# A change to a kernel

A Trainium2 kernel in Tile for eight cores. Each change is traced through the code before it is run; then its result is given, and at the end why.

## The inputs

From the reference program:

~~~python
D_MODEL = 1024
BATCH = 1
SEQ = 512
DEPTH = 2
N_META = 16
C_CONV = D_MODEL
CONV_K = 31
HEAD_DIM = 64
N_HEADS = D_MODEL // (2 * HEAD_DIM)
V_DIM = 2 * HEAD_DIM
Q_W = N_HEADS * 2 * HEAD_DIM
K_W = N_HEADS * 2 * HEAD_DIM
V_W = N_HEADS * V_DIM
GATE_W = 2 * D_MODEL
N_IN = 2 * C_CONV + Q_W + K_W + V_W + GATE_W
SPLITS = (2 * C_CONV, 2 * C_CONV + Q_W, 2 * C_CONV + Q_W + K_W, 2 * C_CONV + Q_W + K_W + V_W)
D_FF = 4 * D_MODEL
ROPE_THETA = 10000.0
BLOCK_Q = 128
NORM_EPS = 1e-6
SUBLN_EPS = 1e-5
kernel_name = 'hybrid_conformer_conv_diff_attn_gated'
_drawn_inputs = setup_float32
def setup_float32(seed: int = 0) -> dict:
    key = jax.random.key(0)
    ks = jax.random.split(key, 20)
    f32 = jnp.float32
    nrm = lambda k, shape, s: jax.random.normal(k, shape, f32) * s
    return {
        'x': nrm(ks[0], (BATCH, SEQ, D_MODEL), 1.0),
        'meta_tokens': nrm(ks[1], (N_META, D_MODEL), 1.0),
        'norm_mix': 1.0 + nrm(ks[2], (DEPTH, D_MODEL), 0.02),
        'w_in': nrm(ks[3], (DEPTH, D_MODEL, N_IN), D_MODEL ** -0.5),
        'b_glu': nrm(ks[4], (DEPTH, 2 * C_CONV), 0.02),
        'conv_w': nrm(ks[5], (DEPTH, CONV_K, C_CONV), CONV_K ** -0.5),
        'conv_b': nrm(ks[6], (DEPTH, C_CONV), 0.02),
        'conv_ln_g': 1.0 + nrm(ks[7], (DEPTH, C_CONV), 0.02),
        'conv_ln_b': nrm(ks[8], (DEPTH, C_CONV), 0.02),
        'w_pw': nrm(ks[9], (DEPTH, C_CONV, D_MODEL), C_CONV ** -0.5),
        'b_pw': nrm(ks[10], (DEPTH, D_MODEL), 0.02),
        'q_norm': 1.0 + nrm(ks[11], (DEPTH, HEAD_DIM), 0.02),
        'k_norm': 1.0 + nrm(ks[12], (DEPTH, HEAD_DIM), 0.02),
        'lambdas': nrm(ks[13], (DEPTH, 4, HEAD_DIM), 0.1),
        'subln': 1.0 + nrm(ks[14], (DEPTH, V_DIM), 0.02),
        'w_o': nrm(ks[15], (DEPTH, D_MODEL, D_MODEL), D_MODEL ** -0.5),
        'norm_mlp': 1.0 + nrm(ks[16], (DEPTH, D_MODEL), 0.02),
        'w_up': nrm(ks[17], (DEPTH, D_MODEL, D_FF), D_MODEL ** -0.5),
        'w_down': nrm(ks[18], (DEPTH, D_FF, D_MODEL), 0.5 * D_FF ** -0.5),
    }
def setup_float32(seed=0):
    import zlib
    import numpy as np
    out = dict(_drawn_inputs(seed))
    spreads = {}
    factors = {'norm_mix': 2.897,
     'b_glu': 5.955,
     'conv_b': 3.32,
     'conv_ln_g': 5.775,
     'conv_ln_b': 6.531,
     'b_pw': 3.861,
     'q_norm': 5.998,
     'k_norm': 7.381,
     'subln': 5.524,
     'norm_mlp': 3.897}
    for name, (base, spread) in spreads.items():
        noise = np.random.default_rng([zlib.crc32(name.encode()), seed]).standard_normal(out[name].shape)
        drawn = base * np.exp(spread * noise) if base else spread * noise
        out[name] = __import__('jax').numpy.asarray(drawn.astype(out[name].dtype))
    for name, factor in factors.items():
        out[name] = (out[name] * factor).astype(out[name].dtype)
    return out
def setup_inputs():
    return {k: jnp.asarray(v).astype(jnp.bfloat16) for k, v in setup_float32(0).items()}
~~~

## The kernel

This version passes the check below. Parts that the changes do not touch are left out, as marked.

~~~python
import math
import ml_dtypes
import numpy as np
import concourse.bass as bass
from concourse import mybir
BF = mybir.dt.bfloat16
F32 = mybir.dt.float32
AF = mybir.ActivationFunctionType
OP = mybir.AluOpType
AX = mybir.AxisListType
ALL = ("core_a", "core_b", "hbm")
GROUPS = [list(range(8))]
DEPTH = 2
D = 1024
TOK = 528
META = 16
NCH = 2
NT = TOK // NCH
BLK = 88
NB = TOK // BLK
BPC = NB // NCH
# ... lines 22 to 26 left out
def input_shard_spec():
    return {
        "x": (None, None, ALL),
        "meta_tokens": (None, ALL),
        "norm_mix": (None, ALL),
        "norm_mlp": (None, ALL),
        "conv_w": (None, None, ALL),
        "conv_b": (None, ALL),
        "conv_ln_g": (None, ALL),
        "conv_ln_b": (None, ALL),
        "w_pw": (None, None, ALL),
        "b_pw": (None, ALL),
        "w_o": (None, None, ALL),
        "w_up": (None, None, ALL),
        "w_down": (None, ALL, None),
    }
def _bf(a):
    return np.asarray(a, dtype=np.float32).astype(ml_dtypes.bfloat16)
def _constants():
    p = np.arange(128)
    inv = 1.0 / (10000.0 ** (np.arange(0, 64, 2, dtype=np.float32) / 64.0))
    ang = np.arange(TOK, dtype=np.float32)[None, :] * inv.astype(np.float32)[p % 32][:, None]
    sign = np.where((p % 64) < 32, -1.0, 1.0)[:, None]
    cs = np.stack([np.cos(ang), np.sin(ang) * sign], axis=1).astype(np.float32)
    partner = (p // 64) * 64 + (p % 64 + 32) % 64
    rot = np.zeros((128, 128), np.float32)
    rot[partner, p] = 1.0
    blk = ((p[:, None] // 64) == (p[None, :] // 64)).astype(np.float32) / 64.0
    mask = np.zeros((128, 128), np.float32)
    q = np.arange(BLK)
    mask[:BLK, :BLK] = np.where(q[None, :] > q[:, None], NEG, 0.0)
    pk = np.concatenate(
        [
            np.eye(128, dtype=np.float32),
            blk,
# ... lines 62 to 89 stand in the diff
        tc.sbuf_pool(name="wts", bufs=1) as wp,
        tc.sbuf_pool(name="xch", bufs=1) as xp,
        tc.sbuf_pool(name="st", bufs=1) as sp,
        tc.sbuf_pool(name="wk", bufs=2) as wk,
        tc.psum_pool(name="acc", bufs=3) as pacc,
        tc.psum_pool(name="pair", bufs=2) as ppair,
        tc.psum_pool(name="tp", bufs=1) as ptp,
    ):
        def acc():
            return pacc.tile([128, 512], F32, name="acc")
        def pair():
            return ppair.tile([128, 2, 512], F32, name="pair")
# ... lines 102 to 181 stand in the diff
        nc.vector.memset(epsc[:, 2:3], SUB_EPS)
        ones8 = cp.tile([8, 2, 128], F32, name="ones8")
        nc.vector.memset(ones8[:, 0, :], 1.0)
        nc.vector.memset(ones8[:, 1, :], EPS / D)
        sel2 = cp.tile([128, 2, 2], BF, name="sel2")
        nc.vector.memset(sel2[:], 0.0)
        nc.vector.memset(sel2[:, 0, 0:1], 1.0)
# ... lines 189 to 221 stand in the diff
            nc.vector.tensor_tensor(
                out=lt[:],
                in0=cwt[:, l, :].rearrange("p (j c) -> p j c", j=4).unsqueeze(2).to_broadcast([32, 4, 4, 32]),
                in1=taps[:, 0:4].unsqueeze(1).unsqueeze(3).to_broadcast([32, 4, 4, 32]),
                op=OP.mult,
            )
            ps = acc()
            for j in range(4):
                nc.tensor.matmul(
                    ps[:, 8 * j : 8 * j + 8],
                    lt[:, j].rearrange("p t c -> p (t c)"),
                    taps[:, 4:12],
                    start=True,
                    stop=True,
                )
            w = cp.tile([128, 4, 8, 32], BF, name=f"wcv{l}")
            nc.vector.tensor_tensor(
                out=w[:],
                in0=ps[:, 0:32].rearrange("p (j m) -> p j m", j=4).unsqueeze(3).to_broadcast([128, 4, 8, 32]),
                in1=eye32.unsqueeze(1).unsqueeze(1).to_broadcast([128, 4, 8, 32]),
                op=OP.mult,
            )
            wcv.append(w)
        def xb(n, shape, dt=BF):
            return xp.tile(shape, dt, name=n)
        C = range(NCH)
        def per_chunk(n, shape, dt=BF):
            bufs = [xb(f"{n}{c}", shape, dt) for c in C]
            shared_bufs.extend(bufs)
            return {(l, c): bufs[c] for l in range(DEPTH) for c in C}
        shared_bufs = []
        e_u = per_chunk("eu", [128, 8, NT])
        aem = [xb(f"aem{c}", [128, 2, 8, NT]) for c in C]
        e_a = {(l, c): aem[c][:, 0] for l in range(DEPTH) for c in C}
        e_m = {(l, c): aem[c][:, 1] for l in range(DEPTH) for c in C}
        shared_bufs.extend(aem)
        e_v = per_chunk("ev", [128, 8, NT])
        e_d = per_chunk("ed", [128, 8, NT])
        s_u = per_chunk("su", [8, NT], F32)
        s_v = per_chunk("sv", [8, NT], F32)
        s_c = per_chunk("sc", [16, NT], F32)
        e_o = {
            c: aem[c][0:BLK].rearrange("p a r f -> p (a r f)")[:, 0 : BPC * D].rearrange(
                "p (b r f) -> p b r f", b=BPC, r=8
            )
            for c in C
        }
        shared = [t[:] for t in shared_bufs]
        n_sends = NCH * (8 * DEPTH + 2)
        with tc.collective(replica_groups=GROUPS, shared_outs=shared, sems=n_sends) as cc:
            free_sems = list(cc.sems)
            def send(dst, src, **pat):
                sem = free_sems.pop(0)
                inc = cc.remote_dma_broadcast_einops(dst, src, remote_sem=sem, **pat)
                cc.wait_inc(sem, inc, acquire=[dst])
            h = sp.tile([128, TOK], F32, name="h")
            padw = 31 + TOK
            abuf = [sp.tile([128, padw + 1], BF, name="abuf")] * DEPTH
            rep = [sp.tile([128, 4, 28 + TOK], BF, name="rep")] * DEPTH
            qkf = [sp.tile([128, 2, TOK], F32, name="qkf")] * DEPTH
            vtok = [sp.tile([BLK, NB, 128], BF, name="vtok")] * DEPTH
            nc.gpsimd.memset(abuf[0][:, 0:31], 0.0)
            def sl(c):
                return slice(c * NT, (c + 1) * NT)
# ... lines 286 to 299 stand in the diff
                nc.tensor.matmul(ps[0:1, 0:NT], onec[:], sq[:], start=True, stop=True)
# ... lines 301 to 306 stand in the diff
                ln = wk.tile([128, NT], F32, name="rln", tag="f1", bufs=6)
                nc.scalar.activation(out=ln[:], in_=ps[:, 0:NT], func=AF.Ln, scale=1.0 / D, bias=epsc[:, 0:1])
                r = wk.tile([128, NT], F32, name="rbc")
                nc.scalar.activation(out=r[:], in_=ln[:], func=AF.Exp, scale=scale_exp)
                return r
            def sigmoid_inplace(z, shape, tag, dt=BF):
                etag, ebufs = ("f1", 6) if len(shape) == 2 else ("f2", 4)
                e = wk.tile(shape, F32, name=f"sge{tag}", tag=etag, bufs=ebufs)
                nc.scalar.activation(out=e[:], in_=z, func=AF.Exp, scale=-1.0)
                nc.scalar.activation(out=e[:], in_=e[:], func=AF.Ln, bias=1.0)
                s = wk.tile(shape, dt, name=f"sgs{tag}")
                nc.scalar.activation(out=s[:], in_=e[:], func=AF.Exp, scale=-1.0)
                return s
            state = {}
            def proj(l, c, s, ps_ap, lo=False):
                srcs = [e_u[l, c]] + ([e_v[l, c]] if lo else [])
                for i, e in enumerate(srcs):
                    for k in range(8):
                        nc.tensor.matmul(
                            ps_ap,
                            win[l][:, s, k, :],
# ... lines 328 to 331 left out
            def stage_glu(l, c):
                r = rstd_bc(s_u[l, c], -0.5)
                state["r", l, c] = r
                pg = acc()
                proj(l, c, 1, pg[:, 0:NT])
                gz = wk.tile([128, NT], BF, name="gz", tag="b1", bufs=8)
                nc.vector.tensor_tensor(out=gz[:], in0=pg[:, 0:NT], in1=r[:], op=OP.mult)
                nc.vector.tensor_scalar(
                    out=gz[:], in0=gz[:], scalar1=col("b_glu", l, 1), scalar2=CLAMP, op0=OP.add, op1=OP.max
                )
                sg = sigmoid_inplace(gz[:], [128, NT], "g")
                pa = acc()
# ... lines 344 to 350 stand in the diff
                    in1=sg[:],
                    op0=OP.add,
                    op1=OP.mult,
                )
                x0, x1 = (0, 28 + NT) if c == 0 else (28 + NT, 28 + TOK)
                w = x1 - x0
                for jj in range(2):
                    pr = pair()
                    for u in range(2):
                        j = 2 * jj + u
                        for t in range(4):
                            nc.tensor.matmul(
                                pr[32 * t : 32 * t + 32, u, 0:w],
                                ident[:, 32 * j : 32 * j + 32],
                                abuf[l][:, x0 + t : x1 + t],
                                start=True,
                                stop=True,
                                tile_position=(0, 32 * t),
                            )
                    dst = rep[l][:, 2 * jj : 2 * jj + 2, x0:x1]
                    if jj == 0:
# ... lines 372 to 377 stand in the diff
                proj(l, c, 2, pqk[:, 0, 0:NT], lo=(l == 0))
                proj(l, c, 3, pqk[:, 1, 0:NT], lo=(l == 0))
                pin = pqk[:, :, 0:NT]
                qkb = wk.tile([128, 2, NT], F32, name="qkb", tag="f2", bufs=4)
                nc.scalar.activation(out=qkb[:], in_=pin, func=AF.Copy)
                sq = wk.tile([128, 2, NT], BF, name="qksq", tag="b2", bufs=3)
                nc.scalar.activation(out=sq[:], in_=pin, func=AF.Square)
                pv = acc()
                proj(l, c, 4, pv[:, 0:NT])
                vT = wk.tile([128, NT], BF, name="vT", tag="b1", bufs=8)
                nc.vector.tensor_tensor(out=vT[:], in0=pv[:, 0:NT], in1=r[:], op=OP.mult)
                prot = pair()
                pss = pair()
                for i in range(2):
                    nc.tensor.matmul(prot[:, i, 0:NT], rotm, qkb[:, i, :], start=True, stop=True)
                for i in range(2):
                    nc.tensor.matmul(pss[:, i, 0:NT], blk64, sq[:, i, :], start=True, stop=False)
                    nc.tensor.matmul(pss[:, i, 0:NT], ones8[:, 1, :], s_u[l, c][:], start=False, stop=True)
                rq = wk.tile([128, 2, NT], F32, name="rqk", tag="f2", bufs=4)
                nc.scalar.activation(out=rq[:], in_=pss[:, :, 0:NT], func=AF.Ln, bias=epsc[:, 1:2])
                nc.scalar.activation(out=rq[:], in_=rq[:], func=AF.Exp, scale=-0.5)
                t1 = wk.tile([128, 2, NT], F32, name="rt1", tag="f2", bufs=4)
                t2 = wk.tile([128, 2, NT], F32, name="rt2", tag="f2", bufs=4)
                for i, n in enumerate(("q_norm", "k_norm")):
                    nc.vector.scalar_tensor_tensor(
                        out=t1[:, i, :],
                        in0=qkb[:, i, :],
                        scalar=col(n, l),
                        in1=cs[:, 0, sl(c)],
                        op0=OP.mult,
                        op1=OP.mult,
                    )
                    nc.vector.scalar_tensor_tensor(
# ... lines 411 to 415 left out
                        op1=OP.mult,
                    )
                nc.vector.tensor_tensor(out=t1[:], in0=t1[:], in1=t2[:], op=OP.add)
                nc.vector.tensor_tensor(out=qkf[l][:, :, sl(c)], in0=t1[:], in1=rq[:], op=OP.mult)
                tv = tpt()
                for b in range(BPC):
                    nc.tensor.transpose(tv[0:BLK, 128 * b : 128 * b + 128], vT[:, BLK * b : BLK * b + BLK], ident)
                nc.vector.tensor_copy(
                    out=vtok[l][:, BPC * c : BPC * c + BPC, :],
                    in_=tv[0:BLK, 0 : 128 * BPC].rearrange("p (b e) -> p b e", b=BPC),
                )
            def stage_gates(l, c):
                r = state["r", l, c]
                gz = wk.tile([128, 2, NT], BF, name="gz2", tag="b2", bufs=3)
                for i in range(2):
                    pg = acc()
                    proj(l, c, 5 + i, pg[:, 0:NT])
                    nc.vector.tensor_tensor(out=gz[:, i, :], in0=pg[:, 0:NT], in1=r[:], op=OP.mult)
                nc.vector.tensor_scalar(out=gz[:], in0=gz[:], scalar1=CLAMP, scalar2=None, op0=OP.max)
                state["sg", l, c] = sigmoid_inplace(gz[:], [128, 2, NT], "ca")
            def stage_conv(l, c):
                pc = acc()
                for m in range(8):
                    for j in range(4):
                        nc.tensor.matmul(
                            pc[32 * j : 32 * j + 32, 0:NT],
                            wcv[l][:, j, m, :],
                            rep[l][:, j, c * NT + 4 * m : c * NT + 4 * m + NT],
                            start=(m == 0),
                            stop=(m == 7),
# ... lines 446 to 452 stand in the diff
                nc.tensor.matmul(ps[0:2, 0:NT], sel2[:, 0, :], cb[:], start=True, stop=False)
                nc.tensor.matmul(ps[0:2, 0:NT], sel2[:, 1, :], cq[:], start=False, stop=True)
                st = wk.tile([2, NT], F32, name="cst", tag="s1", bufs=3)
# ... lines 456 to 472 stand in the diff
                xh = wk.tile([128, NT], BF, name="lnxh", tag="b1", bufs=8)
                nc.vector.tensor_tensor(out=xh[:], in0=xc[:], in1=var[:], op=OP.mult)
                nc.vector.tensor_scalar(
                    out=xh[:], in0=xh[:], scalar1=col("conv_ln_g", l), scalar2=col("conv_ln_b", l), op0=OP.mult, op1=OP.add
                )
                xm = wk.tile([128, NT], BF, name="lnxm", tag="b1", bufs=8)
# ... lines 479 to 486 stand in the diff
                    i = c * BPC + bi
                    nk = BLK * (i + 1)
                    qs = slice(BLK * i, BLK * i + BLK)
                    n0 = min(nk, 440)
                    parts = [(0, n0)] + ([(n0, nk)] if nk > n0 else [])
                    tiles = []
                    for x0, x1 in parts:
                        ps = pair()
                        w = x1 - x0
                        view = ps[0:BLK, :, 0:w]
                        diag = x1 == nk
                        for cm in range(2):
                            hd = slice(64 * cm, 64 * cm + 64)
# ... lines 500 to 502 left out
                        if diag:
                            for cm in range(2):
                                nc.tensor.matmul(
                                    view[:, cm, w - BLK : w],
                                    ident[0:BLK, 0:BLK],
                                    maskb[0:BLK, 0:BLK],
# ... lines 509 to 511 left out
                        tiles.append((x0, x1, view))
                    np_ = len(tiles)
                    mx = wk.tile([BLK, 2, 2], F32, name="mx")
                    for pi, (x0, x1, view) in enumerate(tiles):
                        nc.vector.reduce_max(out=mx[:, pi, :], in_=view, axis=AX.X)
# ... lines 517 to 522 left out
                    for pi, (x0, x1, view) in enumerate(tiles):
                        for cm in range(2):
                            nc.scalar.activation(
# ... lines 526 to 528 left out
                                scale=0.125,
                                bias=nm[:, cm : cm + 1],
# ... lines 531 to 567 left out
                nc.scalar.activation(out=osq[:], in_=po[:, 0:NT], func=AF.Square)
                pm = acc()
                nc.tensor.matmul(pm[:, 0:NT], ones128, osq[:], start=True, stop=True)
                orr = wk.tile([128, NT], F32, name="orr", tag="f1", bufs=6)
                nc.scalar.activation(out=orr[:], in_=pm[:, 0:NT], func=AF.Ln, bias=epsc[:, 2:3])
                nc.scalar.activation(out=orr[:], in_=orr[:], func=AF.Exp, scale=-0.5)
                ma = wk.tile([128, NT], F32, name="ma")
                sg = state["sg", l, c]
                nc.vector.scalar_tensor_tensor(
                    out=ma[:], in0=po[:, 0:NT], scalar=subg[:, l : l + 1], in1=sg[:, 1, :], op0=OP.mult, op1=OP.mult
                )
                nc.vector.tensor_tensor(out=ma[:], in0=ma[:], in1=orr[:], op=OP.mult)
                state["ma", l, c] = ma
            def stage_pw(l, c):
                pp = acc()
                for k in range(8):
                    nc.tensor.matmul(pp[:, 0:NT], wpw[l][:, k, :], e_a[l, c][:, k, :], start=(k == 0), stop=(k == 7))
                sg, ma = state["sg", l, c], state["ma", l, c]
                mc = wk.tile([128, NT], F32, name="mc", tag="f1", bufs=6)
                nc.vector.scalar_tensor_tensor(
                    out=mc[:], in0=pp[:, 0:NT], scalar=col("b_pw", l), in1=sg[:, 0, :], op0=OP.add, op1=OP.mult
                )
                mb = wk.tile([128, NT], BF, name="mb", tag="b1", bufs=8)
                nc.vector.tensor_tensor(out=mb[:], in0=mc[:], in1=ma[:], op=OP.add)
                send(e_m[l, c], mb[:], repeat="R p f -> S p R f")
            def stage_wo(l, c):
                pp = acc()
                for k in range(8):
                    nc.tensor.matmul(pp[:, 0:NT], wo[l][:, k, :], e_m[l, c][:, k, :], start=(k == 0), stop=(k == 7))
                nc.vector.tensor_tensor(out=h[:, sl(c)], in0=pp[:, 0:NT], in1=h[:, sl(c)], op=OP.add)
# ... lines 598 to 603 stand in the diff
                        nc.tensor.matmul(
                            pp[:, 0:NT],
                            wup[l][:, k, 128 * m : 128 * m + 128],
                            e_v[l, c][:, k, :],
                            start=(k == 0),
# ... lines 609 to 615 stand in the diff
                    pp = pair()
                    for u in range(2):
                        for m in range(4):
                            o0 = 128 * (2 * j + u)
                            nc.tensor.matmul(
                                pp[:, u, 0:NT],
                                wdn[l][:, m, o0 : o0 + 128],
                                ff[:, m, :],
                                start=(m == 0),
# ... lines 625 to 634 stand in the diff
                for k in range(8):
                    nc.tensor.matmul(pp[:, 0:NT], ident, e_d[l, c][:, k, :], start=(k == 0), stop=(k == 7))
                t = wk.tile([128, NT], F32, name="dsum", tag="f1", bufs=6)
                nc.vector.tensor_tensor(out=t[:], in0=pp[:, 0:NT], in1=r2[:], op=OP.mult)
                if l + 1 < DEPTH:
                    nc.vector.tensor_tensor(out=h[:, sl(c)], in0=t[:], in1=h[:, sl(c)], op=OP.add)
                    norm_send(l + 1, c, "norm_mix", e_u[l + 1, c], s_u[l + 1, c])
                else:
                    ob = wk.tile([128, NT], BF, name="ob", tag="b1", bufs=8)
                    nc.vector.tensor_tensor(out=ob[:], in0=t[:], in1=h[:, sl(c)], op=OP.add)
                    tv = tpt()
                    for b in range(BPC):
                        nc.tensor.transpose(tv[0:BLK, 128 * b : 128 * b + 128], ob[:, BLK * b : BLK * b + BLK], ident)
                    os_ = wk.tile([BLK, BPC, 128], BF, name="os")
                    nc.vector.tensor_copy(
                        out=os_[:], in_=tv[0:BLK, 0 : 128 * BPC].rearrange("p (b e) -> p b e", b=BPC)
                    )
                    send(e_o[c], os_[:], repeat="R p b f -> S p b R f")
            def stage_out(c):
                if c == 0:
                    nc.sync.dma_start(
                        out=out[0, 0 : BLK - META, :], in_=e_o[0][META:BLK, 0, :, :].rearrange("p r f -> p (r f)")
# ... lines 657 to 659 left out
                    b0 = 0
                t0 = (c * BPC + b0) * BLK - META
                t1 = (c * BPC + BPC) * BLK - META
                nc.scalar.dma_start(
# ... lines 664 to 669 stand in the diff
                    nc.tensor.transpose(
# ... lines 671 to 695 stand in the diff
~~~

## The check

Each version is built for the chip and then run in the instruction-level simulator with its race detector on. The run must end, and the outputs must be finite and agree with the reference within bounds. A version can fail by a data race, a semaphore race, a deadlock, NaN or inf, wrong values, a read of memory that it has not written, or a refusal by the build. The simulator fills memory that was never written with NaN and refuses most reads of bytes that still belong to an earlier tile. Tile gives a tile its slot at its first write; tiles of one tag take their slots in the order in which the code first writes them, while other ready work may be reordered; a deadlock over slots is found when the kernel is built.

## Change 1, to the kernel above

~~~diff
--- before.py
+++ after.py
@@ -62,28 +62,30 @@
             mask,
             np.ones((128, 128), np.float32) / 128.0,
             np.tile(np.eye(32, dtype=np.float32), (4, 1)),
+            np.zeros((128, 12), np.float32),
         ],
         axis=1,
     )
     tau = np.arange(32)
     tsel = (tau[:, None] % 4 == np.arange(4)[None, :]).astype(np.float32)
     msel = (tau[:, None] // 4 == np.arange(8)[None, :]).astype(np.float32)
-    taps = np.concatenate([tsel, msel], axis=1)
-    f = np.zeros((16, 256), np.float32)
-    f[0::2, 0:128] = 1.0 / D
-    f[1::2, 128:256] = 1.0 / D
-    return cs, _bf(pk), _bf(taps), f, rot
+    pk[0:32, 544:556] = np.concatenate([tsel, msel], axis=1)
+    f = np.zeros((128, 256), np.float32)
+    f[0:16:2, 0:128] = 1.0 / D
+    f[1:16:2, 128:256] = 1.0 / D
+    pf = np.concatenate([rot, f, cs.reshape(128, 2 * TOK)], axis=1)
+    return _bf(pk), pf
 def kernel(tc, ins, outs):
     nc = tc.nc
     out = outs[0]
-    cs_np, pk_np, taps_np, f_np, rot_np = _constants()
-    cs_d = nc.inline_tensor(cs_np, name="rope_cs")
+    pk_np, pf_np = _constants()
     pk_d = nc.inline_tensor(pk_np, name="pack_bf")
-    taps_d = nc.inline_tensor(taps_np, name="tap_sel")
-    rot_d = nc.inline_tensor(rot_np, name="rot_f32")
-    f_d = nc.inline_tensor(f_np, name="mean_sel")
-    pid = nc.sync.partition_id()
-    off = pid * 128
+    pf_d = nc.inline_tensor(pf_np, name="pack_f32")
+    sync_dep = mybir.DependencyInfo(mybir.DependencyClass.Sync, mybir.DependencyReason.DATA)
+    def after(inst, ref):
+        tc.add_manual_dep(inst.ins, ref.ins.name, sync_dep, reason="load pacing")
+    off = nc.sync.partition_id() * 128
+    off_act = nc.scalar.partition_id() * 128
     nc.scalar.preload_act_table_set("natural_log_exp_and_others")
     with (
         tc.sbuf_pool(name="const", bufs=1) as cp,
@@ -102,80 +104,70 @@
         def tpt():
             return ptp.tile([128, 1024], BF, name="tp")
         xt = cp.tile([BLK, NB, 128], BF, name="xt")
+        pk = cp.tile([128, 556], BF, name="pk")
+        vec0 = cp.tile([2, 128], BF, name="vec0")
+        xsrc = ins["x"][0, BLK - META :, :].rearrange("(b p) c -> p b c", p=BLK)
         nc.sync.dma_start(out=xt[0:META, 0, :], in_=ins["meta_tokens"][:, :])
+        nc.scalar.dma_start(out=xt[:, 1:BPC, :], in_=xsrc[:, 0 : BPC - 1, :])
         nc.sync.dma_start(out=xt[META:BLK, 0, :], in_=ins["x"][0, 0 : BLK - META, :])
-        nc.scalar.dma_start(
-            out=xt[:, 1:NB, :],
-            in_=ins["x"][0, BLK - META :, :].rearrange("(b p) c -> p b c", p=BLK),
-        )
-        pk = cp.tile([128, 544], BF, name="pk")
-        nc.scalar.dma_start(out=pk[:], in_=pk_d[:, :])
+        nc.scalar.dma_start(out=pk[:, 0:128], in_=pk_d[:, 0:128])
+        nc.gpsimd.dma_start(out=vec0[:], in_=ins["norm_mix"][:, :])
+        nc.scalar.dma_start(out=xt[:, BPC:NB, :], in_=xsrc[:, BPC - 1 :, :])
         ident = pk[:, 0:128]
         blk64 = pk[:, 128:256]
         maskb = pk[:, 256:384]
         ones128 = pk[:, 384:512]
         eye32 = pk[:, 512:544]
-        vec = cp.tile([64, 128], BF, name="vec")
+        taps = pk[0:32, 544:556]
+        SEC_ORDER = [1, 0, 3, 2, 4, 5, 6]
+        win = [wp.tile([128, 7, 8, 128], BF, name=f"win{l}") for l in range(DEPTH)]
+        wpw = [wp.tile([128, 8, 128], BF, name=f"wpw{l}") for l in range(DEPTH)]
+        wo = [wp.tile([128, 8, 128], BF, name=f"wo{l}") for l in range(DEPTH)]
+        wup = [wp.tile([128, 8, 512], BF, name=f"wup{l}") for l in range(DEPTH)]
+        wdn = [wp.tile([128, 4, 1024], BF, name=f"wdn{l}") for l in range(DEPTH)]
+        def load_win(l, secs, ref=None):
+            src = ins["w_in"][l].rearrange("(k p) (s c) -> p s k c", p=128, s=7)
+            for s in secs:
+                d = nc.sync.dma_start(out=win[l][:, s], in_=src[:, s, :, bass.ds(off, 128)])
+                if ref is not None:
+                    after(d, ref)
+        def load_sq(l, ref):
+            for t, n in ((wpw, "w_pw"), (wo, "w_o")):
+                after(nc.sync.dma_start(out=t[l][:], in_=ins[n][l].rearrange("(k p) c -> p k c", p=128)), ref)
+        def load_ff(l, t, n, ref, parts):
+            src = ins[n][l].rearrange("(k p) c -> p k c", p=128)
+            step = src.shape[1] // 2
+            for u in parts:
+                ks = slice(u * step, u * step + step)
+                after(nc.sync.dma_start(out=t[l][:, ks, :], in_=src[:, ks, :]), ref)
+        load_win(0, SEC_ORDER[0:2])
+        vec = cp.tile([32, 128], BF, name="vec")
         nc.gpsimd.memset(vec[:], 0.0)
-        names = ["norm_mix", "norm_mlp", "conv_b", "conv_ln_g", "conv_ln_b", "b_pw", "subln"]
-        col_of = {}
-        row = 0
-        for n in names:
-            nc.sync.dma_start(out=vec[row : row + 2, :], in_=ins[n][:, :])
-            col_of[n] = row
-            row += 2
-        nc.sync.dma_start(
-            out=vec[row : row + 4, :],
-            in_=ins["b_glu"].rearrange("l (s c) -> (l s) c", s=2)[:, bass.ds(off, 128)],
+        col_of = {"b_glu": 0}
+        nc.scalar.dma_start(
+            out=vec[0:4, :],
+            in_=ins["b_glu"].rearrange("l (s c) -> (l s) c", s=2)[:, bass.ds(off_act, 128)],
         )
-        col_of["b_glu"] = row
-        row += 4
-        for n in ("q_norm", "k_norm"):
-            for h in range(2):
-                nc.scalar.dma_start(out=vec[row : row + 2, 64 * h : 64 * h + 64], in_=ins[n][:, :])
+        row = 4
+        for n in ["norm_mlp", "conv_b", "conv_ln_g", "conv_ln_b", "b_pw", "subln"]:
+            nc.scalar.dma_start(out=vec[row : row + 2, :], in_=ins[n][:, :])
             col_of[n] = row
             row += 2
         for n in ("q_norm", "k_norm"):
-            for h in range(2):
-                for u in range(2):
-                    nc.scalar.dma_start(
-                        out=vec[row : row + 2, 64 * h + 32 * u : 64 * h + 32 * u + 32],
-                        in_=ins[n][:, 32 * (1 - u) : 32 * (1 - u) + 32],
-                    )
-            col_of[n + "_p"] = row
+            nc.scalar.dma_start(
+                out=vec[row : row + 2, :].rearrange("r (h d) -> r h d", h=2),
+                in_=ins[n][:, :].unsqueeze(1).to_broadcast([DEPTH, 2, 64]),
+            )
+            col_of[n] = row
             row += 2
-        win, wpw, wo, wup, wdn = [], [], [], [], []
-        SEC_ORDER = [1, 0, 3, 2, 4, 5, 6]
-        for l in range(DEPTH):
-            wi = wp.tile([128, 7, 8, 128], BF, name=f"win{l}")
-            src = ins["w_in"][l].rearrange("(k p) (s c) -> p s k c", p=128, s=7)
-            for s in SEC_ORDER:
-                nc.sync.dma_start(out=wi[:, s], in_=src[:, s, :, bass.ds(off, 128)])
-            a = wp.tile([128, 8, 128], BF, name=f"wpw{l}")
-            nc.sync.dma_start(out=a[:], in_=ins["w_pw"][l].rearrange("(k p) c -> p k c", p=128))
-            b = wp.tile([128, 8, 128], BF, name=f"wo{l}")
-            nc.sync.dma_start(out=b[:], in_=ins["w_o"][l].rearrange("(k p) c -> p k c", p=128))
-            u = wp.tile([128, 8, 512], BF, name=f"wup{l}")
-            nc.sync.dma_start(out=u[:], in_=ins["w_up"][l].rearrange("(k p) c -> p k c", p=128))
-            dn = wp.tile([128, 4, 1024], BF, name=f"wdn{l}")
-            nc.sync.dma_start(out=dn[:], in_=ins["w_down"][l].rearrange("(k p) c -> p k c", p=128))
-            win.append(wi), wpw.append(a), wo.append(b), wup.append(u), wdn.append(dn)
-        rotm = cp.tile([128, 128], F32, name="rotm")
-        nc.scalar.dma_start(out=rotm[:], in_=rot_d[:, :])
-        cs = cp.tile([128, 2, TOK], F32, name="cs")
-        nc.scalar.dma_start(out=cs[:], in_=cs_d[:, :, :])
-        taps = cp.tile([32, 12], BF, name="taps")
-        nc.scalar.dma_start(out=taps[:], in_=taps_d[:, :])
-        fsel = cp.tile([16, 256], F32, name="fsel")
-        nc.scalar.dma_start(out=fsel[:], in_=f_d[:, :])
+        nc.scalar.dma_start(out=pk[:, 128:556], in_=pk_d[:, 128:556])
+        pf = cp.tile([128, 384 + 2 * TOK], F32, name="pf")
+        rotm = pf[:, 0:128]
+        fsel = pf[0:16, 128:384]
+        cs = pf[:, 384:].rearrange("p (a t) -> p a t", a=2)
         lamt = cp.tile([128, DEPTH, 4, 64], BF, name="lamt")
-        nc.scalar.dma_start(
-            out=lamt[:].rearrange("p l f d -> p (l f d)"),
-            in_=ins["lambdas"].rearrange("l f d -> (l f d)").unsqueeze(0).to_broadcast([128, DEPTH * 256]),
-        )
         cwt = cp.tile([32, DEPTH, 128], BF, name="cwt")
         nc.gpsimd.memset(cwt[:], 0.0)
-        nc.scalar.dma_start(out=cwt[1:32, :, :], in_=ins["conv_w"].rearrange("l t c -> t l c"))
         epsc = cp.tile([128, 3], F32, name="epsc")
         nc.vector.memset(epsc[:, 0:1], EPS)
         nc.vector.memset(epsc[:, 1:2], EPS * EPS)
@@ -189,33 +181,49 @@
         nc.vector.memset(sel2[:, 1, 1:2], 1.0)
         onec = cp.tile([128, 1], BF, name="onec")
         nc.vector.memset(onec[:], 1.0)
-        vps = tpt()
-        nc.tensor.transpose(vps[:, 0:64], vec[:], ident[0:64, 0:64])
-        cols = cp.tile([128, 64], F32, name="cols")
-        nc.vector.tensor_copy(out=cols[:], in_=vps[:, 0:64])
+        cols0 = cp.tile([128, 2], F32, name="cols0")
+        vps0 = tpt()
+        nc.tensor.transpose(vps0[:, 0:2], vec0[:], ident[0:2, 0:2])
+        nc.vector.tensor_copy(out=cols0[:], in_=vps0[:, 0:2])
+        cols = cp.tile([128, 32], F32, name="cols")
+        colsp = cp.tile([128, 4], F32, name="colsp")
         def col(n, l, i=0):
+            if n == "norm_mix":
+                return cols0[:, l : l + 1]
+            if n.endswith("_p"):
+                i0 = col_of[n[:-2]] - col_of["q_norm"] + l
+                return colsp[:, i0 : i0 + 1]
             base = col_of[n]
             idx = base + 2 * l + i if n == "b_glu" else base + l
             return cols[:, idx : idx + 1]
         subg = cp.tile([128, DEPTH], F32, name="subg")
-        lam_init = [0.8 - 0.6 * math.exp(-0.3 * l) for l in range(DEPTH)]
-        for l in range(DEPTH):
-            nc.vector.tensor_scalar(
-                out=subg[:, l : l + 1], in0=col("subln", l), scalar1=1.0 - lam_init[l], scalar2=None, op0=OP.mult
-            )
-        lprod = cp.tile([128, DEPTH * 2, 64], F32, name="lprod")
-        lv = lamt[:].rearrange("p l (h two) d -> p (l h) two d", two=2)
-        nc.vector.tensor_tensor(out=lprod[:], in0=lv[:, :, 0, :], in1=lv[:, :, 1, :], op=OP.mult)
-        lsum = cp.tile([128, DEPTH * 2], F32, name="lsum")
-        nc.vector.reduce_sum(out=lsum[:], in_=lprod[:], axis=AX.X)
-        lex = cp.tile([128, DEPTH, 2], F32, name="lex")
-        nc.scalar.activation(out=lex[:].rearrange("p l h -> p (l h)"), in_=lsum[:], func=AF.Exp)
         nlam = cp.tile([128, DEPTH], F32, name="nlam")
-        nc.vector.tensor_tensor(out=nlam[:], in0=lex[:, :, 1], in1=lex[:, :, 0], op=OP.subtract)
-        for l in range(DEPTH):
-            nc.vector.tensor_scalar(
-                out=nlam[:, l : l + 1], in0=nlam[:, l : l + 1], scalar1=-lam_init[l], scalar2=None, op0=OP.add
-            )
+        def column_consts():
+            vps = tpt()
+            nc.tensor.transpose(vps[:, 0:32], vec[:], ident[0:32, 0:32])
+            nc.vector.tensor_copy(out=cols[:], in_=vps[:, 0:32])
+        def lambda_consts():
+            q0 = col_of["q_norm"]
+            pp = acc()
+            nc.tensor.matmul(pp[:, 0:4], rotm, cols[:, q0 : q0 + 4], start=True, stop=True)
+            nc.vector.tensor_copy(out=colsp[:], in_=pp[:, 0:4])
+            lam_init = [0.8 - 0.6 * math.exp(-0.3 * l) for l in range(DEPTH)]
+            for l in range(DEPTH):
+                nc.vector.tensor_scalar(
+                    out=subg[:, l : l + 1], in0=col("subln", l), scalar1=1.0 - lam_init[l], scalar2=None, op0=OP.mult
+                )
+            lprod = cp.tile([128, DEPTH * 2, 64], F32, name="lprod")
+            lv = lamt[:].rearrange("p l (h two) d -> p (l h) two d", two=2)
+            nc.vector.tensor_tensor(out=lprod[:], in0=lv[:, :, 0, :], in1=lv[:, :, 1, :], op=OP.mult)
+            lsum = cp.tile([128, DEPTH * 2], F32, name="lsum")
+            nc.vector.reduce_sum(out=lsum[:], in_=lprod[:], axis=AX.X)
+            lex = cp.tile([128, DEPTH, 2], F32, name="lex")
+            nc.scalar.activation(out=lex[:].rearrange("p l h -> p (l h)"), in_=lsum[:], func=AF.Exp)
+            nc.vector.tensor_tensor(out=nlam[:], in0=lex[:, :, 1], in1=lex[:, :, 0], op=OP.subtract)
+            for l in range(DEPTH):
+                nc.vector.tensor_scalar(
+                    out=nlam[:, l : l + 1], in0=nlam[:, l : l + 1], scalar1=-lam_init[l], scalar2=None, op0=OP.add
+                )
         wcv = []
         def layer_consts(l):
             lt = wk.tile([32, 4, 4, 32], BF, name="cvl")
@@ -286,14 +294,13 @@
             def norm_send(l, c, gname, dst, sdst, lo=None):
                 hs = h[:, sl(c)]
                 hb = wk.tile([128, NT], BF, name="hb", tag="b1", bufs=8)
-                nc.scalar.activation(out=hb[:], in_=hs, func=AF.Copy, scale=col(gname, l))
+                last = nc.scalar.activation(out=hb[:], in_=hs, func=AF.Copy, scale=col(gname, l))
                 send(dst[:], hb[:], repeat="R p f -> S p R f")
                 if lo is not None:
                     hl = wk.tile([128, NT], BF, name="hl", tag="b1", bufs=8)
-                    nc.vector.scalar_tensor_tensor(
+                    last_lo = nc.vector.scalar_tensor_tensor(
                         out=hl[:], in0=hs, scalar=col(gname, l), in1=hb[:], op0=OP.mult, op1=OP.subtract
                     )
-                    send(lo[:], hl[:], repeat="R p f -> S p R f")
                 sq = wk.tile([128, NT], BF, name="hsq", tag="b1", bufs=8)
                 nc.scalar.activation(out=sq[:], in_=hs, func=AF.Square)
                 ps = acc()
@@ -301,6 +308,9 @@
                 st = wk.tile([1, NT], F32, name="hst", tag="s1", bufs=3)
                 nc.vector.tensor_copy(out=st[:], in_=ps[0:1, 0:NT])
                 send(sdst[:], st[:], repeat="R p f -> S (R p) f")
+                if lo is None:
+                    return last
+                return last, last_lo, lambda: send(lo[:], hl[:], repeat="R p f -> S p R f")
             def rstd_bc(sstat, scale_exp):
                 ps = acc()
                 nc.tensor.matmul(ps[:, 0:NT], ones8[:, 0, :], sstat[:], start=True, stop=True)
@@ -344,7 +354,7 @@
                 proj(l, c, 0, pa[:, 0:NT])
                 za = wk.tile([128, NT], F32, name="za", tag="f1", bufs=6)
                 nc.vector.tensor_tensor(out=za[:], in0=pa[:, 0:NT], in1=r[:], op=OP.mult)
-                nc.vector.scalar_tensor_tensor(
+                last = nc.vector.scalar_tensor_tensor(
                     out=abuf[l][:, 31 + c * NT : 31 + (c + 1) * NT],
                     in0=za[:],
                     scalar=col("b_glu", l, 0),
@@ -372,6 +382,7 @@
                         nc.scalar.activation(out=dst, in_=pr[:, :, 0:w], func=AF.Copy)
                     else:
                         nc.vector.tensor_copy(out=dst, in_=pr[:, :, 0:w])
+                return last
             def stage_qkv(l, c):
                 r = state["r", l, c]
                 pqk = pair()
@@ -446,7 +457,7 @@
                             tile_position=(0, 32 * j),
                         )
                 cb = wk.tile([128, NT], BF, name="cvb")
-                nc.scalar.activation(out=cb[:], in_=pc[:, 0:NT], func=AF.Identity, bias=col("conv_b", l))
+                last = nc.scalar.activation(out=cb[:], in_=pc[:, 0:NT], func=AF.Identity, bias=col("conv_b", l))
                 cq = wk.tile([128, NT], BF, name="cvq", tag="b1", bufs=8)
                 nc.vector.tensor_tensor(out=cq[:], in0=cb[:], in1=cb[:], op=OP.mult)
                 ps = acc()
@@ -456,17 +467,19 @@
                 nc.vector.tensor_copy(out=st[:], in_=ps[0:2, 0:NT])
                 send(s_c[l, c][:], st[:], repeat="R p f -> S (R p) f")
                 state["cb", l, c] = cb
+                return last
             def stage_ln(l, c):
                 cb = state["cb", l, c]
-                pm = pair()
-                nc.tensor.matmul(pm[:, 0, 0:NT], fsel[:, 0:128], s_c[l, c][:], start=True, stop=True)
-                nc.tensor.matmul(pm[:, 1, 0:NT], fsel[:, 128:256], s_c[l, c][:], start=True, stop=True)
+                pm0 = acc()
+                nc.tensor.matmul(pm0[:, 0:NT], fsel[:, 0:128], s_c[l, c][:], start=True, stop=True)
+                pm1 = acc()
+                nc.tensor.matmul(pm1[:, 0:NT], fsel[:, 128:256], s_c[l, c][:], start=True, stop=True)
                 m2 = wk.tile([128, NT], F32, name="lnm2", tag="f1", bufs=6)
-                nc.scalar.activation(out=m2[:], in_=pm[:, 0, 0:NT], func=AF.Square)
+                nc.scalar.activation(out=m2[:], in_=pm0[:, 0:NT], func=AF.Square)
                 xc = wk.tile([128, NT], F32, name="lnxc", tag="f1", bufs=6)
-                nc.vector.tensor_tensor(out=xc[:], in0=cb[:], in1=pm[:, 0, 0:NT], op=OP.subtract)
+                nc.vector.tensor_tensor(out=xc[:], in0=cb[:], in1=pm0[:, 0:NT], op=OP.subtract)
                 var = wk.tile([128, NT], F32, name="lnvar", tag="f1", bufs=6)
-                nc.vector.tensor_tensor(out=var[:], in0=pm[:, 1, 0:NT], in1=m2[:], op=OP.subtract)
+                nc.vector.tensor_tensor(out=var[:], in0=pm1[:, 0:NT], in1=m2[:], op=OP.subtract)
                 nc.vector.tensor_scalar(out=var[:], in0=var[:], scalar1=0.0, scalar2=None, op0=OP.max)
                 nc.scalar.activation(out=var[:], in_=var[:], func=AF.Ln, bias=epsc[:, 0:1])
                 nc.scalar.activation(out=var[:], in_=var[:], func=AF.Exp, scale=-0.5)
@@ -479,8 +492,9 @@
                 nc.vector.tensor_scalar(out=xm[:], in0=xh[:], scalar1=CLAMP, scalar2=None, op0=OP.max)
                 sg = sigmoid_inplace(xm[:], [128, NT], "ln")
                 a2 = wk.tile([128, NT], BF, name="lna2", tag="b1", bufs=8)
-                nc.vector.tensor_tensor(out=a2[:], in0=xh[:], in1=sg[:], op=OP.mult)
+                last = nc.vector.tensor_tensor(out=a2[:], in0=xh[:], in1=sg[:], op=OP.mult)
                 send(e_a[l, c], a2[:], repeat="R p f -> S p R f")
+                return last
             def stage_attn(l, c):
                 po = acc()
                 for bi in range(BPC):
@@ -598,6 +612,7 @@
                 norm_send(l, c, "norm_mlp", e_v[l, c], s_v[l, c])
             def stage_mlp(l, c):
                 ff = wk.tile([128, 4, NT], BF, name="ff")
+                marks = []
                 for m in range(4):
                     pp = acc()
                     for k in range(8):
@@ -609,7 +624,7 @@
                             stop=(k == 7),
                         )
                     rl = wk.tile([128, NT], F32, name="rl", tag="f1", bufs=6)
-                    nc.scalar.activation(out=rl[:], in_=pp[:, 0:NT], func=AF.Relu)
+                    marks.append(nc.scalar.activation(out=rl[:], in_=pp[:, 0:NT], func=AF.Relu))
                     nc.vector.tensor_tensor(out=ff[:, m, :], in0=rl[:], in1=rl[:], op=OP.mult)
                 dn = wk.tile([128, 8, NT], BF, name="dnp", tag="dnp", bufs=2)
                 for j in range(4):
@@ -625,10 +640,13 @@
                                 stop=(m == 3),
                             )
                     if j % 2 == 0:
-                        nc.scalar.activation(out=dn[:, 2 * j : 2 * j + 2, :], in_=pp[:, :, 0:NT], func=AF.Copy)
+                        marks.append(
+                            nc.scalar.activation(out=dn[:, 2 * j : 2 * j + 2, :], in_=pp[:, :, 0:NT], func=AF.Copy)
+                        )
                     else:
                         nc.vector.tensor_copy(out=dn[:, 2 * j : 2 * j + 2, :], in_=pp[:, :, 0:NT])
                 send(e_d[l, c][:], dn[:], rearrange="R p S f -> S p R f")
+                return marks
             def stage_sum(l, c):
                 r2 = rstd_bc(s_v[l, c], -1.0)
                 pp = acc()
@@ -664,6 +682,7 @@
                     out=out[0, t0:t1, :].rearrange("(b p) f -> p b f", p=BLK),
                     in_=e_o[c][:, b0:BPC, :, :].rearrange("p b r f -> p b (r f)"),
                 )
+            firsts = []
             for c in range(NCH):
                 tx = tpt()
                 for b in range(BPC):
@@ -671,25 +690,46 @@
                         tx[:, BLK * b : BLK * b + BLK], xt[:, c * BPC + b, :], ident[0:BLK, 0:BLK]
                     )
                 nc.vector.tensor_copy(out=h[:, sl(c)], in_=tx[:, 0:NT])
-                norm_send(0, c, "norm_mix", e_u[0, c], s_u[0, c], lo=e_v[0, c])
-            for l in range(DEPTH):
-                layer_consts(l)
+                firsts.append(norm_send(0, c, "norm_mix", e_u[0, c], s_u[0, c], lo=e_v[0, c]))
+            hb1, hl1, _ = firsts[1]
+            load_win(0, SEC_ORDER[2:4], hb1)
+            for f in firsts:
+                f[2]()
+            column_consts()
+            after(nc.scalar.dma_start(out=pf[:], in_=pf_d[:, :]), hl1)
+            load_win(0, SEC_ORDER[4:7], hl1)
+            after(
+                nc.scalar.dma_start(
+                    out=lamt[:].rearrange("p l f d -> p (l f d)"),
+                    in_=ins["lambdas"].rearrange("l f d -> (l f d)").unsqueeze(0).to_broadcast([128, DEPTH * 256]),
+                ),
+                hl1,
+            )
+            after(nc.scalar.dma_start(out=cwt[1:32, :, :], in_=ins["conv_w"].rearrange("l t c -> t l c")), hl1)
             for l in range(DEPTH):
                 for c in C:
-                    stage_glu(l, c)
+                    glu_i = stage_glu(l, c)
+                    if l == 0 and c == 0:
+                        lambda_consts()
+                        for i in range(DEPTH):
+                            layer_consts(i)
+                    if c == 0:
+                        load_sq(l, glu_i)
                     stage_qkv(l, c)
                     stage_gates(l, c)
-                    stage_conv(l, c)
-                for c in C:
-                    stage_ln(l, c)
+                    cv = stage_conv(l, c)
+                    load_ff(l, wup, "w_up", cv, [c])
+                    ln_i = stage_ln(l, c)
+                    load_ff(l, wdn, "w_down", ln_i, [c])
                     stage_attn(l, c)
-                for c in C:
                     stage_pw(l, c)
-                for c in C:
                     stage_wo(l, c)
-                for c in C:
-                    stage_mlp(l, c)
-                for c in C:
+                    m_i = stage_mlp(l, c)
+                    if l == 0:
+                        if c == 0:
+                            load_win(1, SEC_ORDER[0:2], m_i[0])
+                            load_win(1, SEC_ORDER[2:4], m_i[2])
+                            load_win(1, SEC_ORDER[4:7], m_i[4])
                     stage_sum(l, c)
             for c in C:
                 stage_out(c)
~~~

### Trace

1. Hunks in order.
 - `_constants`: `taps` moves into `pk` (544 to 556 columns); `rot`, `f` and `cs` become one fp32 `pf`.
 - Kernel head: two inline tensors, an `after` helper, `off_act` from the scalar engine.
 - Loads: `xt` split in three, `pk` split in two, new `vec0`, `vec` cut from 64 to 32 rows. Weight tiles `win`, `wpw`, `wo`, `wup`, `wdn` are made early but loaded by `load_win`, `load_sq`, `load_ff`.
 - Column constants: `cols0`, `cols`, `colsp`, with `column_consts` and `lambda_consts`; tags `tp` and `acc`.
 - `norm_send`: the low-part send becomes a closure, so `free_sems` is popped in another order.
 - `stage_glu`, `stage_conv`, `stage_ln`, `stage_mlp`: return instructions; `stage_ln` uses two `acc` tiles for one `pair`.
 - Main body: paced loads; the per-stage chunk loops merge into one `for c in C` body.

2. Packed constants. The old pack is 128+128+128+128+32 = 544 columns, and 12 zero columns give 556. `pk[0:32, 544:556]` takes 4+8 columns. `pf` is 128+256+1056 = 1440 columns, and the tile is `384 + 2 * TOK` = 1440. `cs = pf[:, 384:]` viewed as (2, 528) matches the reshape. `fsel` is rows 0 to 15, columns 128 to 383, where `f[0:16:2]` and `f[1:16:2]` lie. All indices agree.

3. Column rows. `b_glu` takes 0 to 3, six names take 4 to 15, `q_norm` takes 16 and 17, `k_norm` 18 and 19. That is 20 of 32, and the memset covers the remainder. `norm_mix` goes through `vec0`, transposed into two bf16 columns. An even run of 2-byte transpose outputs puts each element at its own address, as the Trainium skill's PSUM page states for pairs that fill an aligned word. `cols0` is written before the first `norm_send`. Closed.

4. Do the `_p` columns still hold the partner halves? `rot[partner, p] = 1`, so `rotm.T @ cols[:, 16:20]` gives row p the value of row partner(p), the old half swap. `colsp` index for `k_norm_p` is 18-16+l = 2+l. `lambda_consts` runs after `stage_glu(0, 0)` and before `stage_qkv(0, 0)`, the first reader. Its operands `pf`, `cols` and `lamt` are written by lines above it. `layer_consts(0)` and `(1)` run there also, before `stage_conv(0, 0)`, after `cwt` is loaded. Closed.

5. Send count. Per (l, c): `e_u`, `s_u`, `s_c`, `e_a`, `e_m`, `e_v`, `s_v`, `e_d` = 8. Per chunk one low part and one `e_o`. 2*(16+2) = 36 = `NCH * (8 * DEPTH + 2)`. Every core pops in the same order. Does a late low-part send collide with the `norm_mlp` send into the same `e_v` buffer? A `norm_mlp` send follows `stage_wo`, which needs `e_m` from every core; each of those needs `ma`, hence that core's attention and its `proj(..., lo=True)` reads. Ordered by data.

6. Can held slots block? Tag `b1` has 8 slots. The first two `norm_send` calls write `hb`, `hl`, `hsq` twice: 6 tiles, with both `hl` waiting on the closures. The closures run before `stage_glu` asks for more. `tp` has one slot: `vps0`, two `tx`, then `vps`, each emptied by its copy before the next. `acc` has 3; `stage_ln` holds `pm0` and `pm1`. No block seen.

7. Pacing edges. `load_win(0, SEC_ORDER[2:4], hb1)` waits on an activation fed by `xt` and `cols0`, neither of which needs those sections. The `pf` load on scalar waits on `hl1`, which needs only `hb1`, `h` and `cols0`. Each `ref` exists before its load in code, so these edges point backwards. No cycle shows in the printed lines.

8. Merged loop, activations. For l = 0, c = 0, attention uses blocks 0 to 2 only. Conv reads `rep` up to 28+264, written by the c = 0 branch `(0, 28 + NT)`, which reads `abuf` up to 31+264. For c = 1 everything of chunk 0 is already there. For l = 1, c = 0 the reused `abuf`, `rep`, `qkf` and `vtok` are overwritten after both chunks of layer 0 read them. Closed.

9. Merged loop, weights. `win[0]` gets sections 1, 0, then 3, 2, then 4, 5, 6 before `stage_glu(0, 0)`: complete. `load_sq(l, glu_i)` loads `wpw` and `wo` whole at c = 0. `win[1]` gets all seven sections in the l = 0, c = 0 trip, before layer 1.

10. Are `wup` and `wdn` complete before their first reader? The calls are `load_ff(l, wup, "w_up", cv, [c])` and `load_ff(l, wdn, "w_down", ln_i, [c])`. In `load_ff`, `step = src.shape[1] // 2`: `wup` has shape [128, 8, 512], so step = 4; `wdn` has [128, 4, 1024], so step = 2. `parts` is `[c]`, a single half.
 - l = 0, c = 0: `wup[0][:, 0:4, :]` and `wdn[0][:, 0:2, :]` are loaded.
 - The same trip then calls `m_i = stage_mlp(l, c)`, with no further load. Its matmul takes `wup[l][:, k, 128 * m : 128 * m + 128]` for `range(8)`. Trips k = 0 to 3 read loaded bytes; k = 4 reads `wup[0][:, 4, 0:128]`, which no earlier instruction writes.
 - l = 0, c = 1: `ks = slice(4, 8)` loads the second half, after chunk 0's MLP in code.
 The old order, with `stage_mlp` in its own chunk loop, would have seen both halves; merging removes that.

11. Can scheduling rescue it? Tile tracks dependencies in traced order, so the later load into k = 4..7 is a write after read and waits for chunk 0's matmuls. Moreover, the load is paced by `cv` of chunk 1, issued still later in code. No edge makes the matmul wait for that load. The tile already has its slot from the first half's write, so the missing half does not leave the tile without an address.

12. What do the bytes hold? `wup0` sits in pool `wts` with `bufs=1` and its own name, so no earlier tile of its tag used the slot, and the old whole-tile load is gone. The bytes are never written, and the simulator fills such bytes with NaN. `wdn[0][:, 2, :]` and `[:, 3, :]` are read in the same way later in that stage, from `ff[:, m, :]` already spoiled. Layer 1 repeats the pattern with `wup[1]` and `wdn[1]`.

13. Weighing. The constants, semaphores, slots and reused receive buffers hold. The certain fault, on every schedule, is the k = 4 matmul in `stage_mlp(0, 0)` reading the unloaded half of `wup[0]`. It is a read of never-written memory; if the simulator lets it go on, NaN follows through `rl`, `ff` and `e_d`. The read comes before any NaN output, so the forecast is a read of unwritten memory, with NaN the alternative name for the same fault.

Verdict before the run: it reads memory that it has not written, or goes out of bounds (chance of passing: 3 in 100).

### Result

The version read memory that it had not written, or went out of bounds.

~~~text
concourse.bass_interp.WorkerFailure: Worker process crashed during simulation: 2 (exit code 1), 3 (exit code 1), 4 (exit code 1), 5 (exit code 1), 6 (exit code 1), 7 (exit code 1), 8 (exit code 1)
Worker 2 raised RuntimeError: Attempt to read data for sbuf tensor wup0_138 (id: 15) accessed memory that's uninitialized
(The other workers' errors are in this exception's `raised`, and on stderr.)
~~~

## Trying a fix

Step 10 already found this: `wup0_138` in the message is `wup[0]`, whose rows 4 to 7 `stage_mlp(0, 0)` reads although `[c]` loads one half. `wdn` has the same slip. A repair must issue both halves in trip c = 0, keeping `cv` and `ln_i` as pacing.

~~~diff
--- before.py
+++ after.py
@@ -719,7 +719,9 @@
                     stage_gates(l, c)
                     cv = stage_conv(l, c)
-                    load_ff(l, wup, "w_up", cv, [c])
+                    if c == 0:
+                        load_ff(l, wup, "w_up", cv, [0, 1])
                     ln_i = stage_ln(l, c)
-                    load_ff(l, wdn, "w_down", ln_i, [c])
+                    if c == 0:
+                        load_ff(l, wdn, "w_down", ln_i, [0, 1])
                     stage_attn(l, c)
                     stage_pw(l, c)
~~~

Both halves of `wup[l]` and `wdn[l]` are now written in code before `stage_mlp(l, 0)`, so its matmuls wait for them; chunk 1 reads the same bytes. The number of loads, the tiles and the space stay the same, and `cv` and `ln_i` come before the MLP, so no cycle appears. The run stopped early, so a fault of the merged loop in receive buffers could still show; steps 5 to 9 speak against one. Chance of passing: 88 in 100.

The patched version passed the check.

The run confirms that the loads before `stage_mlp(l, 0)` cover both halves in both layers, and that no second fault shows in the simulator; the patched version was not run on a chip. The patch cures the fault but gives up pacing the second halves by chunk 1's `cv` and `ln_i`. "must issue both halves in trip c = 0" is too strict: any place before `stage_mlp(l, 0)` would do.

## Why change 1 failed

The rule that decides the case, that a version can fail by a read of memory that it has not written, comes from the check. Before the change these lines were safe because one load filled the whole of each `wup` and `wdn` tile ahead of the stages. In the patched version the two half loads stand before the first `stage_mlp` of their layer, and Tile makes the matmuls wait for them.

A chip would be harmed too: chunk 0 would multiply by whatever SBUF held there, since by the code no load of that half precedes the matmul (not run).

The trace in hindsight. The forecast of the trace was right; steps 10 and 12 decided it, and both hold. Step 1's count is loose: `xt` is now loaded by four DMAs where there were three, since the one load of `xt[:, 1:NB, :]` became two. Step 7 covers only printed lines, and step 6 leaves the left-out attention lines uncounted. The first result already settled that the build accepts the kernel, so no slot deadlock arose there. The pass of the patched version also covers, in the simulator, what the first run could not reach: the paced loads of layer 1, the rest of the merged loop and the other reused receive buffers.

To carry over. When whole weight loads are split into parts issued per loop trip and the loops are merged, check that every part that a trip reads is issued before that trip's reader, taking the reader's full index range.
